# A change to a kernel

A Trainium2 kernel in Tile. Each change is traced through the code before it is run; then its result is given, and at the end why.

## The inputs

From the reference program:

~~~python
D_MODEL = 2048
BATCH = 1
SEQ = 256
DEPTH = 1
N_BRANCH = 4
BRANCH_W = 1024
POOL_W = BRANCH_W
POOL_WINDOWS = (2, 4, 8, 16)
POOL_GROUPS = len(POOL_WINDOWS)
POOL_GW = POOL_W // POOL_GROUPS
SGU_W = BRANCH_W
SGU_HEADS = 8
SGU_HD = SGU_W // SGU_HEADS
CHUNK = 128
N_Q_HEADS = 16
N_KV_HEADS = 2
Q_PER_KV = N_Q_HEADS // N_KV_HEADS
HEAD_DIM = 64
ATTN_W = N_Q_HEADS * HEAD_DIM
KV_W = N_KV_HEADS * HEAD_DIM
WINDOW = 128
BLOCK = 128
NUM_BUCKETS = 32
MAX_DISTANCE = 128
CONV_W = BRANCH_W
CONV_K = 31
ALPHA = (2 * DEPTH) ** 0.25
BETA = (8 * DEPTH) ** -0.25
LN_EPS = 1e-5
IN_SPLITS = (POOL_W, POOL_W,
             SGU_W, SGU_W, SGU_W,
             ATTN_W, KV_W, KV_W, ATTN_W,
             2 * CONV_W, CONV_W,
             N_BRANCH * D_MODEL)
D_IN = sum(IN_SPLITS)
SPLIT_POINTS = [int(p) for p in np.cumsum(IN_SPLITS)[:-1]]
MEM_LEN = 256
EPS = 1e-6
NEG = -1e30
BIG = 1e30
NSA_HEADS = 8
NSA_KV_HEADS = 2
NSA_GROUP = NSA_HEADS // NSA_KV_HEADS
NSA_DK = 128
def setup_inputs(seed=0):
    out = dict(first_inputs(seed))
    for name, value in second_inputs(seed + 1).items():
        if name != "x":
            out[name + "_2"] = value
    return out
def setup_inputs(seed=0):
    import zlib
    import numpy as np
    out = dict(_drawn_inputs(seed))
    spreads = {}
    factors = {'pool_scale': 5.426,
     'sgu_ln_g': 8.0,
     'sgu_ln_b': 8.0,
     'sgu_b': 4.556,
     'attn_sinks': 8.0,
     'rel_bias': 4.983,
     'conv_b': 8.0,
     'conv_ln_g': 6.306,
     'conv_ln_b': 6.868,
     'g_q_2': 3.012,
     'g_kc_2': 7.906,
     'g_ks_2': 5.666,
     'g_kw_2': 5.455,
     'b_gk_2': 3.682,
     'g_gla_out_2': 3.175,
     'g_cross_2': 8.0,
     'g_mem_2': 8.0,
     'g_cq_2': 8.0,
     'g_ck_2': 8.0,
     'g_ffn_2': 8.0}
    for name, (base, spread) in spreads.items():
        noise = np.random.default_rng([zlib.crc32(name.encode()), seed]).standard_normal(out[name].shape)
        drawn = base * np.exp(spread * noise) if base else spread * noise
        out[name] = jnp.asarray(drawn.astype(out[name].dtype))
    for name, factor in factors.items():
        out[name] = (out[name] * factor).astype(out[name].dtype)
    return out
~~~

## The kernel

This version passes the check below. Parts that the changes do not touch are left out, as marked.

~~~python
import math
import itertools
from contextlib import ExitStack
import concourse.bass as bass
import concourse.tile as tile
from concourse import mybir
from concourse.masks import make_identity
from concourse._compat import with_exitstack
F32 = mybir.dt.float32
F32R = mybir.dt.float32r
BF16 = mybir.dt.bfloat16
AF = mybir.ActivationFunctionType
ALU = mybir.AluOpType
AX = mybir.AxisListType
PSUM = bass.MemoryType.PSUM
P = 128
T = 256
D = 2048
W = 1024
DFF = 5632
NFF = DFF // P
CONV_K = 31
ALPHA = 2 ** 0.25
LN_EPS = 1e-5
EPS = 1e-6
NCMP = 15
TM = 552
@with_exitstack
def tile_two_blocks(ctx: ExitStack, tc: tile.TileContext, a: dict, out, parts=(1, 2)):
    nc = tc.nc
    V, S, PE, G = nc.vector, nc.scalar, nc.tensor, nc.gpsimd
    cst = ctx.enter_context(tc.tile_pool(name="cst", bufs=1))
    st = ctx.enter_context(tc.tile_pool(name="st", bufs=3))
    ev = ctx.enter_context(tc.tile_pool(name="ev", bufs=4))
    sm = ctx.enter_context(tc.tile_pool(name="sm", bufs=4))
    pacc = ctx.enter_context(tc.tile_pool(name="pacc", bufs=2, space=PSUM))
    pps = ctx.enter_context(tc.tile_pool(name="pps", bufs=4, space=PSUM))
    ident = cst.tile([P, P], F32, name="ident")
    make_identity(nc, ident)
    ones = cst.tile([P, P], F32, name="ones")
    V.memset(ones, 1.0)
    eps = cst.tile([P, 3], F32, name="eps")
    V.memset(eps[:, 0:1], LN_EPS)
    V.memset(eps[:, 1:2], EPS)
    V.memset(eps[:, 2:3], EPS * P)
    def hi(offset=5000):
        return tc.high_priority(offset=offset)
    chains = []
    def chain(g):
        if next(g, chains) is not chains:
            chains.append(g)
        return g
    def tick():
        for g in list(chains):
            if next(g, chains) is chains:
                chains.remove(g)
    def finish(*gs):
        for g in gs or list(chains):
            for _ in g:
                pass
            if g in chains:
                chains.remove(g)
    def load_half(src, n=1024, cuts=1):
        wf = st.tile([P, 1024], F32, name="wf", bufs=4)
        wh = st.tile([P, 1024], F32R, name="wh")
        wl = st.tile([P, 1024], F32R, name="wl")
        with hi():
            for c in range(cuts):
                sl = slice(c * n // cuts, (c + 1) * n // cuts)
                nc.sync.dma_start(wf[:, sl], src[:, sl])
                S.copy(wh[:, sl], wf[:, sl])
                V.tensor_sub(wl[:, sl], wf[:, sl], wh[:, sl].bitcast(F32))
        return wh, wl
    def load_w(src):
        return [load_half(src[:, 0:1024]), load_half(src[:, 1024:2048])]
    def split(dst, src):
        S.copy(dst[:, :, 0:T], src)
        V.tensor_sub(dst[:, :, T:2 * T], src, dst[:, :, 0:T].bitcast(F32))
    def new_acc():
        return pacc.tile([P, 2, 512], F32, name="acc")
    def ps_tile():
        return pps.tile([P, 512], F32, name="ps")
    def cm_block(acc, e, w, nk, x, k0=0, first=True, last=True):
        wh, wl, o = w
        for k in range(nk):
            lhs = slice(o + k * P, o + (k + 1) * P)
            begin, end = first and k == 0, last and k == nk - 1
            if not end:
                PE.matmul(acc[:, e, :], lhsT=wh[:, lhs], rhs=x(k0 + k), start=begin, stop=False)
                PE.matmul(acc[:, e, 0:T], lhsT=wl[:, lhs], rhs=x(k0 + k)[:, 0:T], start=False, stop=False)
            else:
                PE.matmul(acc[:, e, 0:T], lhsT=wl[:, lhs], rhs=x(k0 + k)[:, 0:T], start=False, stop=False)
                PE.matmul(acc[:, e, :], lhsT=wh[:, lhs], rhs=x(k0 + k), start=begin, stop=True)
    def cm_pair(srcs, x, pre=None):
        acc = new_acc()
        for i in range(2):
            for e, src in enumerate(srcs):
                wh, wl = pre if pre is not None and (i, e) == (0, 0) else load_half(src[:, 1024 * i:1024 * (i + 1)])
                cm_block(acc, e, (wh, wl, 0), 8, x, k0=8 * i, first=i == 0, last=i == 1)
                tick()
        return acc
    def cm_sum(dst, acc, n=2):
        lo = ev.tile([P, 2, T], F32, name="lo", bufs=2)
        with hi():
            S.copy(lo[:, :n, :], acc[:, :n, T:2 * T])
            return V.tensor_add(dst, acc[:, :n, 0:T], lo[:, :n, :])
    def tm_part(acc, src, g0, g1, nk, n, x):
        for g in range(g0, g1):
            wh, wl = load_half(src(g // 2)[:, (g % 2) * 2 * n:(g % 2 + 1) * 2 * n], 2 * n)
            for kk in range(2):
                k = g * 2 + kk
                cols = slice(kk * n, (kk + 1) * n)
                for h in range(2):
                    xh = x(k)[:, h * P:(h + 1) * P]
                    xl = x(k)[:, T + h * P:T + (h + 1) * P]
                    PE.matmul(acc[:, h, :n], lhsT=xh, rhs=wh[:, cols], start=k == 0, stop=False)
                    PE.matmul(acc[:, h, :n], lhsT=xh, rhs=wl[:, cols], start=False, stop=False)
                    PE.matmul(acc[:, h, :n], lhsT=xl, rhs=wh[:, cols], start=False, stop=k == nk - 1)
            tick()
    def tm_chunk(src, nk, n, x):
        acc = new_acc()
        tm_part(acc, src, 0, nk // 2, nk, n, x)
        return acc
    def rsqrt(dst, src, bias, scale):
        S.activation(dst, src, AF.Sqrt, bias=bias, scale=scale)
        V.reciprocal(dst, dst)
    def bc(ap, n):
        return ap.unsqueeze(2).to_broadcast([ap.shape[0], ap.shape[1], n])
    def bc_mid(ap, n):
        return ap.unsqueeze(1).to_broadcast([ap.shape[0], n, ap.shape[1]])
    act = ctx.enter_context(tc.tile_pool(name="act", bufs=2))
    rbp = ctx.enter_context(tc.tile_pool(name="rbp", bufs=1))
    x16 = ctx.enter_context(tc.tile_pool(name="x16", bufs=1))
    mkv = ctx.enter_context(tc.tile_pool(name="mkv", bufs=1))
    yact_ctx = ExitStack()
    ctx.enter_context(yact_ctx)
    yact = yact_ctx.enter_context(tc.tile_pool(name="yact", bufs=2))
    def act_pair(pool, name):
        t = [pool.tile([P, 8, 512], F32R, name=name) for _ in range(2)]
        return t, (lambda k: t[k // 8][:, k % 8, :])
    def row_bc(pool, name, src, n, **kw):
        t = pool.tile([P, n], F32, name=name, **kw)
        nc.sync.dma_start(t, src.partition_broadcast(P))
        return t
    def block1():
        with ExitStack() as c1:
            sd = c1.enter_context(tc.tile_pool(name="sd", bufs=3))
            s8 = c1.enter_context(tc.tile_pool(name="s8", bufs=4))
            def s8t():
                return s8.tile([P, 8, T], F32, name="s8")
            pv = mkv.tile([P, 280], F32, name="cv")
            xt, x = act_pair(act, "xa")
            pre = None
            for q in range(8):
                xs = ev.tile([P, 2, T], F32, name="ev")
# ... lines 156 to 163 left out
            def sec(col, j, pre=None):
                b = col // P + 2 * j
                return cm_pair([a["win"][b], a["win"][b + 1]], x, pre)
            def silu_sec(col, pre=None, after=None):
                g = s8t()
                for j in range(4):
                    acc = sec(col, j, pre if j == 0 else None)
                    sl = slice(2 * j, 2 * j + 2)
                    cm_sum(g[:, sl, :], acc)
                    sg = ev.tile([P, 2, T], F32, name="ev")
                    S.activation(sg, g[:, sl, :], AF.Sigmoid)
                    last = V.tensor_mul(g[:, sl, :], g[:, sl, :], sg)
                    if after is not None:
                        after(last, j)
                return g
            def yt():
                t = yact.tile([P, 8, 512], F32R, name="ya")
                return t, (lambda k: t[:, k, :])
            ga = silu_sec(1024, pre)
            mixt, mixx = yt()
            with tc.tile_pool(name="poolp", bufs=1) as pp:
                inv = row_bc(pp, "inv", a["inv"], 64).rearrange("p (g t) -> p g t", g=4)
                for hf in range(2):
                    ap = pp.tile([P, 4, 272], F32, name="ap", bufs=2)
# ... lines 188 to 191 left out
                    b0 = pp.tile([P, 4, 272], F32, name="b0")
                    b1 = pp.tile([P, 4, 272], F32, name="b1")
# ... lines 194 to 202 left out
                    for o, s in got:
                        gi = 2 * hf + o // 2
                        m = ev.tile([P, 2, T], F32, name="ev")
# ... lines 206 to 210 left out
            lnr = s8.tile([P, 2, W], F32, name="s8")
            nc.sync.dma_start(lnr[:, 0, :], a["sgu_ln_g"].partition_broadcast(P))
            nc.sync.dma_start(lnr[:, 1, :], a["sgu_ln_b"].partition_broadcast(P))
            sw = s8.tile([P, 2, 8, P], F32, name="s8")
# ... lines 215 to 218 left out
            v = s8.tile([P, 2, W], F32, name="s8")
            vv = mkv.tile([P, 2, P], F32, name="ck")
            for n in range(3):
                acc = tm_chunk(lambda g: a["wvv"][n, g], 16, 384, x)
                with hi():
                    if n < 2:
# ... lines 225 to 228 left out
            for h in range(2):
                bs = sm.tile([P, 2, 6], F32, name="bs")
                mv = sm.tile([P, 2], F32, name="mv")
                for i in range(2):
                    V.bn_stats(bs[:, i, :], v[:, h, i * 512:(i + 1) * 512])
                V.bn_aggr(mv, bs)
                rsqrt(mv[:, 1:2], mv[:, 1:2], eps[:, 0:1], 1.0)
                V.tensor_scalar(v[:, h, :], v[:, h, :], mv[:, 0:1], mv[:, 1:2], op0=ALU.subtract, op1=ALU.mult)
                V.tensor_mul(v[:, h, :], v[:, h, :], lnr[:, 0, :])
                V.tensor_add(v[:, h, :], v[:, h, :], lnr[:, 1, :])
            ug = silu_sec(4096)
            yat, ya = yt()
            pw = load_w(a["poolw"])
            for g in range(4):
# ... lines 243 to 246 left out
                t = ev.tile([P, 2, T], F32, name="ev")
# ... lines 248 to 251 left out
            for j in range(4):
                acc = sec(2048, j)
                t = ev.tile([P, 2, T], F32, name="ev")
# ... lines 255 to 257 left out
            for j in range(4):
# ... lines 259 to 265 left out
                sp = ev.tile([P, 2, T], F32, name="ev")
                V.tensor_add(sp.rearrange("p e (n t) -> p e n t", n=2), psv.rearrange("p e (n t) -> p e n t", n=2),
                             sw[:, 1, 2 * j:2 * j + 2, :].unsqueeze(2).to_broadcast([P, 2, 2, P]))
                V.tensor_mul(sp, sp, ug[:, 2 * j:2 * j + 2, :])
                split(ybt[:, 2 * j:2 * j + 2, :], sp)
            c2 = ExitStack()
            c1.enter_context(c2)
            cp = c2.enter_context(tc.tile_pool(name="cp", bufs=1))
            glu = cp.tile([P, 8, 286], F32, name="glu")
            V.memset(glu[:, :, 0:30], 0.0)
            cy = s8t()
            for j in range(4):
                sg = ev.tile([P, 2, T], F32, name="ev")
                cm_sum(sg, sec(8448, j))
                S.activation(sg, sg, AF.Sigmoid)
                t = ev.tile([P, 2, T], F32, name="ev")
                cm_sum(t, sec(7424, j))
                V.tensor_mul(glu[:, 2 * j:2 * j + 2, 30:], t, sg)
            taps = iter([(c, k) for c in range(8) for k in range(CONV_K)])
            def conv(last, n):
                with tc.issue_after(last.ins):
                    for c, k in itertools.islice(taps, n):
                        y, w = cy[:, c, :], cw[:, c, k:k + 1]
                        if k == 0:
                            V.tensor_scalar(y, glu[:, c, 0:T], w, cb[:, c:c + 1], op0=ALU.mult, op1=ALU.add)
                        else:
                            V.scalar_tensor_tensor(y, glu[:, c, k:k + T], w, y, op0=ALU.mult, op1=ALU.add)
            gd = silu_sec(9472, after=lambda last, j: conv(last, 8))
            merged = x16.tile([P, 16, T], F32, name="x16")
            def merge(i, y, first=False, after=None):
                for j in range(8):
                    g = ev.tile([P, 2, T], F32, name="ev")
                    cm_sum(g, sec(10496 + i * D, j))
                    S.activation(g, g, AF.Sigmoid)
                    acc = new_acc()
                    for e, (wh, wl) in enumerate(load_w(a["wbr"][i, j])):
                        cm_block(acc, e, (wh, wl, 0), 8, y)
                    p = ev.tile([P, 2, T], F32, name="ev")
                    cm_sum(p, acc)
                    m = merged[:, 2 * j:2 * j + 2, :]
                    if first:
                        last = V.tensor_mul(m, g, p)
                    else:
                        V.tensor_mul(p, p, g)
                        last = V.tensor_add(m, m, p)
                    if after is not None:
                        after(last, j)
            merge(0, ya, first=True, after=lambda last, j: conv(last, 14))
            ap_ = c2.enter_context(tc.tile_pool(name="ap", bufs=2))
            kT = ev.tile([P, T], F32, name="ev")
            kd = ap_.tile([P, 2, T], F32, name="kd", bufs=1)
            sink = row_bc(ap_, "sink", a["sinks"], 16, bufs=1)
            acc = cm_pair([a["win"][6144 // P]], x)
            cm_sum(kT.unsqueeze(1), acc, n=1)
            V.tensor_copy(kd[0:64, 0, :], kT[0:64, :])
            V.tensor_copy(kd[64:128, 1, :], kT[64:128, :])
            nc.sync.dma_start(kd[64:128, 0, :], kT[0:64, :])
            nc.sync.dma_start(kd[0:64, 1, :], kT[64:128, :])
            qT = s8t()
            for j in range(4):
                conv(cm_sum(qT[:, 2 * j:2 * j + 2, :], sec(5120, j)), 10)
            gc = silu_sec(6400, after=lambda last, j: conv(last, 10))
            yct, yc = yt()
            def weights(b):
                kv = b // 4
                bt = ap_.tile([P, 2, T], F32, name="bt")
                nc.sync.dma_start(bt, a["bias"][:, 2 * b:2 * b + 2, :])
                G.affine_select(out=bt, in_=bt, pattern=[[0, 2], [-1, T]], compare_op=ALU.is_ge, fill=-1e30,
                                base=P, channel_multiplier=1)
                G.affine_select(out=bt, in_=bt, pattern=[[0, 2], [1, T]], compare_op=ALU.is_ge, fill=-1e30,
                                base=-1, channel_multiplier=-1)
                pr = ap_.tile([P, 2, 384], F32, name="pr")
                for hh in range(2):
                    rows = slice(64 * hh, 64 * hh + 64)
                    ps = ps_tile()
                    PE.matmul(ps[:, 0:P], lhsT=qT[rows, b, 0:P], rhs=kd[rows, kv, 0:P], start=True, stop=True)
                    PE.matmul(ps[:, P:384], lhsT=qT[rows, b, P:T], rhs=kd[rows, kv, :], start=True, stop=True)
                    V.scalar_tensor_tensor(pr[:, hh, 0:P], ps[:, 0:P], 0.125, bt[:, hh, P:T], op0=ALU.mult, op1=ALU.add)
                    V.scalar_tensor_tensor(pr[:, hh, P:384], ps[:, P:384], 0.125, bt[:, hh, :], op0=ALU.mult, op1=ALU.add)
                stt = sm.tile([P, 4, 4], F32, name="stt")
                m, l, es = stt[:, 0, :], stt[:, 1, :], stt[:, 2, :]
                m2 = m.rearrange("p (h n) -> p h n", h=2)
                sk = bc(sink[:, 2 * b:2 * b + 2], 2)
                V.tensor_reduce(m2[:, :, 0:1], pr[:, :, 0:P], axis=AX.X, op=ALU.max)
                V.tensor_reduce(m2[:, :, 1:2], pr[:, :, P:384], axis=AX.X, op=ALU.max)
                V.tensor_tensor(m2, m2, sk, op=ALU.max)
                V.tensor_sub(es.rearrange("p (h n) -> p h n", h=2), sk, m2)
                V.tensor_scalar_mul(m, m, -1.0)
                S.activation(es, es, AF.Exp)
                for hh in range(2):
                    for n, sl in enumerate((slice(0, P), slice(P, 384))):
                        i = 2 * hh + n
                        S.activation(pr[:, hh, sl], pr[:, hh, sl], AF.Exp, bias=m[:, i:i + 1], accum_out=l[:, i:i + 1])
                V.tensor_add(l, l, es)
                V.reciprocal(l, l)
                for hh in range(2):
                    for n, sl in enumerate((slice(0, P), slice(P, 384))):
                        i = 2 * hh + n
                        V.tensor_scalar_mul(pr[:, hh, sl], pr[:, hh, sl], l[:, i:i + 1])
                return pr
            def attention():
                prs = {0: weights(0)}
                yield
                for b in range(8):
                    kv = b // 4
                    if b < 7:
                        prs[b + 1] = weights(b + 1)
                    yield
                    yield
                    pr = prs.pop(b)
                    pts = []
                    for hh in range(2):
                        pt = ps_tile()
                        for n in range(3):
                            PE.transpose(pt[:, n * P:(n + 1) * P], pr[:, hh, n * P:(n + 1) * P], ident)
                        pts.append(ap_.tile([P, 384], F32, name="pts"))
                        S.copy(pts[hh], pt[:, :384])
                    yield
                    po = ps_tile()
                    for hh in range(2):
                        o = po[64 * hh:64 * hh + 64, 0:T]
                        PE.matmul(o, lhsT=vv[:, 0, kv * 64:kv * 64 + 64], rhs=pts[hh][:, 0:T], start=True, stop=False)
                        PE.matmul(o[:, P:T], lhsT=vv[:, 1, kv * 64:kv * 64 + 64], rhs=pts[hh][:, T:384], start=False,
                                  stop=True)
                    yo = ap_.tile([P, 1, T], F32, name="yo", bufs=1)
                    V.tensor_mul(yo[:, 0, :], po[:, 0:T], gc[:, b, :])
                    split(yct[:, b:b + 1, :], yo)
                    yield
                    yield
            att = chain(attention())
            merge(1, yb, after=lambda last, j: conv(last, 4))
            finish(att)
            ydt, yd = yt()
            t = sd.tile([P, T], F32, name="sd")
            V.tensor_reduce(t, cy.rearrange("p c t -> p t c"), axis=AX.X, op=ALU.add)
            ps = ps_tile()
            PE.matmul(ps[:, 0:T], lhsT=ones, rhs=t, start=True, stop=True)
            V.scalar_tensor_tensor(cy, bc_mid(ps[:, 0:T], 8), -1.0 / W, cy, op0=ALU.mult, op1=ALU.add)
            ps = ps_tile()
            for j in range(4):
                sq = sd.tile([P, 2, T], F32, name="sd")
                S.activation(sq, cy[:, 2 * j:2 * j + 2, :], AF.Square)
                V.tensor_add(sq[:, 0, :], sq[:, 0, :], sq[:, 1, :])
                PE.matmul(ps[:, 0:T], lhsT=ones, rhs=sq[:, 0, :], start=j == 0, stop=j == 3)
            rs = sd.tile([P, T], F32, name="sd")
            rsqrt(rs, ps[:, 0:T], eps[:, 0:1], 1.0 / W)
            for j in range(4):
                sl = slice(2 * j, 2 * j + 2)
                V.tensor_mul(cy[:, sl, :], cy[:, sl, :], bc_mid(rs, 2))
                for c in (2 * j, 2 * j + 1):
                    V.tensor_scalar(cy[:, c, :], cy[:, c, :], cg[:, c:c + 1], cbb[:, c:c + 1], op0=ALU.mult, op1=ALU.add)
                sg = sd.tile([P, 2, T], F32, name="sd")
                S.activation(sg, cy[:, sl, :], AF.Sigmoid)
                V.tensor_mul(sg, sg, cy[:, sl, :])
                V.tensor_mul(sg, sg, gd[:, sl, :])
                split(ydt[:, sl, :], sg)
            merge(2, yc)
            mt = [yact.tile([P, 8, 512], F32R, name="ya") for _ in range(2)]
            def merged_split(last, j):
                with hi():
                    split(mt[j // 4][:, (2 * j) % 8:(2 * j) % 8 + 2, :], merged[:, 2 * j:2 * j + 2, :])
            merge(3, yd, after=merged_split)
        return lambda k: mt[k // 8][:, k % 8, :]
    def out_proj(x1, wname, nk, y, alpha=None, done=None):
        accs = {}
        ng = nk // 2
        order = [(0, 0, ng // 2), (1, 0, ng // 2), (0, ng // 2, ng), (1, ng // 2, ng), (2, 0, ng), (3, 0, ng)]
        for n, g0, g1 in order:
            if g0 == 0:
                accs[n] = new_acc()
            acc = accs[n]
            tm_part(acc, lambda g: a[wname][n, g], g0, g1, nk, 512, y)
            if g1 < ng:
                continue
            sl = slice(n * 512, (n + 1) * 512)
            with hi():
                if alpha is None:
                    for h in range(2):
                        V.tensor_add(x1[:, h, sl], x1[:, h, sl], acc[:, h, :])
                else:
                    V.scalar_tensor_tensor(x1[:, :, sl], x1[:, :, sl], alpha, acc, op0=ALU.mult, op1=ALU.add)
            if done is not None:
                done(n, sl)
    def late_rms(pool, xin, g, dst):
        ss = sm.tile([P, 2, 4], F32, name="lss", bufs=1)
        rb = rbp.tile([P, T], F32, name="lrb")
        def done(n, sl):
            with hi():
                xg = pool.tile([P, 2, 512], F32, name="lxg", bufs=2)
                V.tensor_mul(xg, xin[:, :, sl], bc_mid(g[:, sl], 2))
                for q in range(2):
                    ps = ps_tile()
                    for e in range(2):
                        for h in range(2):
                            PE.transpose(ps[:, e * T + h * P:e * T + (h + 1) * P],
                                         xg[:, h, (2 * q + e) * P:(2 * q + e + 1) * P], ident)
                    k = 4 * n + 2 * q
                    split(dst[k // 8][:, k % 8:k % 8 + 2, :], ps.rearrange("p (e t) -> p e t", e=2))
                for h in range(2):
                    S.activation(xg[:, h, :], xin[:, h, sl], AF.Square, accum_out=ss[:, h, n:n + 1])
        def fin():
            with hi():
                r = sm.tile([P, 2], F32, name="lr")
                V.tensor_reduce(r, ss, axis=AX.X, op=ALU.add)
                rsqrt(r, r, eps[:, 1:2], 1.0 / D)
                t = ev.tile([P, 2, P], F32, name="ev")
                ps = ps_tile()
                for h in range(2):
                    V.tensor_scalar_mul(t[:, h, :], ones, r[:, h:h + 1])
                    PE.matmul(ps[:, h * P:(h + 1) * P], lhsT=t[:, h, :], rhs=ident, start=True, stop=True)
                V.tensor_copy(rb, ps[:, 0:T])
            return rb
        return done, fin
    def rms_to(xin, gname, dst):
        with tc.tile_pool(name="rn", bufs=2) as rp:
            g = row_bc(rp, "grow", a[gname], D, bufs=1)
            hr = []
            for h in range(2):
                r = rp.tile([P, D], F32, name="hrow")
                ss = sm.tile([P, 1], F32, name="ss")
                S.activation(r, xin[:, h, :], AF.Square, accum_out=ss)
                rsqrt(ss, ss, eps[:, 1:2], 1.0 / D)
                V.scalar_tensor_tensor(r, xin[:, h, :], ss, g, op0=ALU.mult, op1=ALU.mult)
                hr.append(r)
# ... lines 490 to 496 left out
    def chan_rms(xT, g, n):
        for o in range(0, n, 512):
            w = min(512, n - o)
            sq = ev.tile([P, 512], F32, name="ev")
            S.activation(sq[:, :w], xT[:, o:o + w], AF.Square)
            yield
            ps = ps_tile()
            PE.matmul(ps[:, :w], lhsT=ones, rhs=sq[:, :w], start=True, stop=True)
            r = ev.tile([P, 512], F32, name="ev")
            rsqrt(r[:, :w], ps[:, :w], eps[:, 1:2], 1.0 / P)
            V.scalar_tensor_tensor(xT[:, o:o + w], xT[:, o:o + w], g, r[:, :w], op0=ALU.mult, op1=ALU.mult)
    def query_rms(acc, qT, j, g, ss, rb=None):
        t = qT[:, 2 * j:2 * j + 2, :]
        cm_sum(t, acc)
        if rb is not None:
            V.tensor_mul(t, t, bc_mid(rb, 2))
        sq = ev.tile([P, 2, T], F32, name="ev")
        S.activation(sq, t, AF.Square)
        yield
        pq = ps_tile()
        for e in range(2):
            for h in range(2):
                c = 2 * e + h
                PE.matmul(pq[:, c:c + 1], lhsT=sq[:, e, h * P:(h + 1) * P], rhs=ones[:, 0:1], start=True, stop=True)
        V.tensor_copy(ss[:, 4 * j:4 * j + 4], pq[:, 0:4])
        V.tensor_scalar_mul(t, t, g)
    pv2 = cst.tile([P, 6], F32, name="pv2")
    ck = mkv.tile([P, 4, T], F32, name="ck")
    cv = mkv.tile([P, 2, 512], F32, name="cv")
    def memory_norm():
        nc.sync.dma_start(pv2, a["pv2"])
        ht, hx = act_pair(act, "xa")
        with tc.tile_pool(name="mem", bufs=1) as mp:
            mem = mp.tile([P, 2, D], F32, name="mem")
            nc.sync.dma_start(mem, a["mem"])
            rms_to(mem, "g_mem", ht)
        return hx
    def memory_kv(hx):
        for j in range(2):
            acc = cm_pair([a["wck"][2 * j], a["wck"][2 * j + 1]], hx)
            cm_sum(ck[:, 2 * j:2 * j + 2, :], acc)
            chain(chan_rms(ck[:, 2 * j:2 * j + 2, :].rearrange("p h t -> p (h t)"), pv2[:, 5:6], 512))
        acc = tm_chunk(lambda g: a["wcv"][0, g], 16, 512, hx)
        S.copy(cv, acc)
        finish()
    def mixers(x1):
        ht, hx = act_pair(yact, "ya")
        with hi():
            rms_to(x1, "g_mix", ht)
        with ExitStack() as c2:
            t8 = c2.enter_context(tc.tile_pool(name="t8", bufs=1))
            gates = t8.tile([P, 2, 24], F32, name="gates")
            bg = row_bc(t8, "bg", a["b_gate"], 24)
            valid = t8.tile([P, 2], F32, name="valid")
            nc.sync.dma_start(valid, a["valid"])
            kl = t8.tile([P, 4, T], F32, name="kl")
            la = t8.tile([P, 2, 2, 512], F32R, name="la")
            lm = t8.tile([P, 7, P], BF16, name="lm")
            mm = t8.tile([P, 9, P], F32R, name="mm")
            xk = t8.tile([P, 4, P], F32, name="xk")
            dq = t8.tile([P, 8], F32, name="dq")
            ssg = t8.tile([P, 8], F32, name="ssg")
            aT = t8.tile([17, T], F32, name="aT")
            ks = t8.tile([P, 4, T], F32, name="ks")
            vc = t8.tile([NCMP, 2, P], F32, name="vc")
            qT = t8.tile([P, 8, T], F32, name="qT")
            rq = t8.tile([P, 16], F32, name="rq")
            kcT = t8.tile([P, 2 * NCMP], F32, name="kcT")
            dist = t8.tile([P, T], F32, name="dist")
            tm = t8.tile([P, 2, TM], F32, name="tm")
            blh = act.tile([P, 2, 32, 60], F32R, name="xa")
            vr = act.tile([P, 2, 2, W], F32, name="xa")
            vl, rl = vr[:, 0], vr[:, 1]
            vs, vw = tm[:, :, 40:296], tm[:, :, 296:552]
            gv = gates.rearrange("p n (h c) -> p c h n", c=3)
            def sec(b):
                return cm_pair([a["win2"][b], a["win2"][b + 1]], hx)
            for n in range(2):
                acc = tm_chunk(lambda g: a["wtm"][n, g], 16, 276, hx)
                with hi():
                    S.copy(tm[:, :, n * 276:(n + 1) * 276], acc[:, :, :276])
            nc.sync.dma_start(dist, a["dist"])
            for q in range(2):
                t = ev.tile([P, 512], F32, name="ev")
# ... lines 581 to 583 left out
            for q in range(3):
                t = ev.tile([P, 384], F32, name="ev")
# ... lines 586 to 594 left out
            with tc.tile_pool(name="cs", bufs=1) as cs:
                pe = cs.tile([P, 2, 32], F32, name="pe")
                nc.sync.dma_start(pe, a["peT"])
                wc2 = cs.tile([P, 2, 2, P], F32, name="wc2")
                nc.sync.dma_start(wc2, a["wc2"])
                two = cs.tile([60, 30], F32, name="two")
                V.tensor_add(two, ident[0:60, 0:30], ident[0:60, 30:60])
                kc = cs.tile([P, 4, T], F32, name="kc")
                blk = cs.tile([P, 32, 30], F32, name="blk")
                wgk = cs.tile([17, 512], F32, name="wgk")
                nc.sync.dma_start(wgk, a["wgk"])
                for h in range(2):
                    ps = ps_tile()
                    PE.matmul(ps, lhsT=aT[:, h * P:(h + 1) * P], rhs=wgk, start=True, stop=True)
                    t = ev.tile([P, 512], F32, name="ev")
# ... lines 610 to 639 left out
                def compressed(i):
                    hid2 = cs.tile([60, 256], F32, name="hid2")
# ... lines 642 to 644 left out
                    hid = cs.tile([30, 256], F32, name="hid")
                    S.activation(hid, ps[0:30, 0:256], AF.Sigmoid)
                    V.tensor_mul(hid, hid, ps[0:30, 0:256])
                    yield
                    ps = ps_tile()
                    for k in range(2):
                        PE.transpose(ps[:, k * 30:(k + 1) * 30], hid[:, k * P:(k + 1) * P], ident[0:30, 0:30])
                    hT = cs.tile([P, 2, 30], F32, name="hT")
                    V.tensor_copy(hT, ps[:, 0:60].rearrange("p (k n) -> p k n", k=2))
                    yield
                    ps = ps_tile()
                    if i == 0:
                        for k in range(2):
                            PE.matmul(ps[:, 0:30], lhsT=wc2[:, 0, k, :], rhs=hT[:, k, :], start=k == 0, stop=k == 1)
                        V.tensor_copy(kcT, ps[:, 0:30])
                        yield from chan_rms(kcT, pv2[:, 1:2], 30)
                    else:
                        for h in range(2):
# ... lines 663 to 666 left out
                def queries(j):
                    chain(query_rms(sec(2 * j), qT, j, pv2[:, 0:1], rq))
                def keys(j):
                    cm_sum(ks[:, 2 * j:2 * j + 2, :], sec(8 + 2 * j))
                    chain(chan_rms(ks[:, 2 * j:2 * j + 2, :].rearrange("p h t -> p (h t)"), pv2[:, 2 + j:3 + j], 512))
                def compress():
                    for i in range(2):
                        for g in range(8):
                            yield
                            hidden(i, g)
                        yield
                        yield from compressed(i)
                cc = chain(compress())
                for j in range(4):
                    queries(j)
                for j in range(2):
                    keys(j)
                finish()
            nb = c2.enter_context(tc.tile_pool(name="nb", bufs=2))
            mixn = nb.tile([P, 2, 8, P], F32, name="mixn", bufs=1)
            ssn = nb.tile([P, 16], F32, name="ssn", bufs=1)
            cb = nb.tile([P, 16, NCMP], F32, name="cb", bufs=1)
            nc.sync.dma_start(cb, a["cbias"])
            pc = nb.tile([P, 16, NCMP], F32, name="pc", bufs=1)
            rsqrt(rq, rq, eps[:, 2:3], 1.0)
            ps = ps_tile()
            psv = ps[:, 0:16 * NCMP].rearrange("p (c n) -> p c n", c=16)
            for c in range(16):
                kv = c // 8
                PE.matmul(psv[:, c, :], lhsT=qT[:, c // 2, (c % 2) * P:(c % 2 + 1) * P],
                          rhs=kcT[:, kv * NCMP:(kv + 1) * NCMP], start=True, stop=True)
            V.tensor_mul(pc, psv, bc(rq, NCMP))
            V.tensor_add(pc, pc, cb)
            mc = sm.tile([P, 16], F32, name="mc", bufs=1)
# ... lines 701 to 709 left out
            def weights(j, c, bh):
                e, n = c // 2, c % 2
                h, kv, nk = 2 * j + e, j // 2, P * (n + 1)
                ps = ps_tile()
                sv = ps[:, 0:2 * nk].rearrange("p (s k) -> p s k", s=2)
                for s in range(2):
                    PE.matmul(sv[:, s, :], lhsT=qT[:, h, n * P:(n + 1) * P], rhs=ks[:, 2 * s + kv, 0:nk],
                              start=True, stop=True)
                pr = nb.tile([P, 2, T], F32, name="pr")
                V.scalar_tensor_tensor(pr[:, :, 0:nk], sv, rq[:, 4 * j + c:4 * j + c + 1], bc_mid(bh[:, T - nk:T], 2),
                                       op0=ALU.mult, op1=ALU.add)
                stt = sm.tile([P, 2, 2], F32, name="st2")
                m, l = stt[:, 0, :], stt[:, 1, :]
                V.tensor_reduce(m, pr[:, :, 0:nk], axis=AX.X, op=ALU.max, negate=True)
                for s in range(2):
                    S.activation(pr[:, s, 0:nk], pr[:, s, 0:nk], AF.Exp, bias=m[:, s:s + 1], accum_out=l[:, s:s + 1])
                V.reciprocal(l, l)
                V.tensor_mul(l, l, gv[:, 1:3, h, n])
                for s in range(2):
                    V.tensor_scalar_mul(pr[:, s, 0:nk], pr[:, s, 0:nk], l[:, s:s + 1])
                return pr
            def sparse():
                prs = {}
                def begin(c):
                    if c % 2 == 0:
                        bh = prs["bh"] = nb.tile([P, T], F32, name="bh", bufs=1)
                        G.tensor_scalar_mul(bh, dist, 2.0 ** -(c // 2 + 1))
                    prs[c] = weights(c // 4, c % 4, prs["bh"])
                begin(0)
                yield
                for i in range(16):
                    j, c = i // 4, i % 4
                    n, kv = c % 2, j // 2
                    if c == 0:
                        pcT = nb.tile([NCMP, 4, P], F32, name="pcT", bufs=1)
# ... lines 745 to 749 left out
                    if i < 15:
                        begin(i + 1)
                    pr = prs.pop(i)
                    pt = ps_tile()
                    for s in range(2):
# ... lines 755 to 757 left out
                    pts = nb.tile([P, 512], F32, name="pts")
                    S.copy(pts[:, :2 * P * (n + 1)], pt[:, :2 * P * (n + 1)])
                    yield
                    o = po[:, c * P:(c + 1) * P]
                    PE.matmul(o, lhsT=pcT[:, c, :], rhs=vc[:, kv, :], start=True, stop=False)
# ... lines 763 to 767 left out
                    if c == 3:
                        pov = po.rearrange("p (e n d) -> p n e d", e=2, n=2)
                        V.tensor_copy(mixn[:, :, 2 * j:2 * j + 2, :], pov)
                        S.activation(pov, pov, AF.Square)
                        V.tensor_reduce(ssn.rearrange("p (n h) -> p n h", n=2)[:, :, 2 * j:2 * j + 2], pov, axis=AX.X,
                                        op=ALU.add)
                    yield
                rsqrt(ssn, ssn, eps[:, 1:2], 1.0 / P)
                mv_ = mixn.rearrange("p n h d -> p (n h) d")
                V.tensor_mul(mv_, mv_, bc(ssn, P))
                V.tensor_mul(mv_, mv_, bc_mid(gno, 16))
            gno = row_bc(nb, "gno", a["g_nsa_out"], P, bufs=1)
            sp = chain(sparse())
            for j in range(2):
                cm_sum(kl[:, 2 * j:2 * j + 2, :], sec(20 + 2 * j))
            for n in range(2):
                acc = tm_chunk(lambda g: a["wvr"][n, g], 16, 512, hx)
                with hi():
                    S.copy(vl[:, :, n * 512:(n + 1) * 512], acc)
            finish(sp)
            ql = t8.tile([P, 4, T], F32, name="ks")
            for j in range(2):
                t = ql[:, 2 * j:2 * j + 2, :]
                cm_sum(t, sec(16 + 2 * j))
                S.mul(t, t, P ** -0.5)
            gx = act.tile([P, 4096], F32, name="xa")
            og = gx[:, 2048:].rearrange("p (n h d) -> p n h d", n=2, h=4)
            ps = ps_tile()
            for j in range(2):
                t = ev.tile([P, 2, T], F32, name="ev")
                V.tensor_mul(t, ql[:, 2 * j:2 * j + 2, :], kl[:, 2 * j:2 * j + 2, :])
                for e in range(2):
                    for n in range(2):
                        c = (2 * j + e) * 2 + n
                        PE.matmul(ps[:, c:c + 1], lhsT=t[:, e, n * P:(n + 1) * P], rhs=ones[:, 0:1], start=True, stop=True)
            V.tensor_copy(dq, ps[:, 0:8])
            X = gx[:, 0:2048].rearrange("p (l h t) -> p l h t", l=8, h=2)
            def factors(j, n):
                for e in range(2):
                    h = 2 * j + e
                    for q in range(2):
                        ps = ps_tile()
                        for r in range(2):
# ... lines 811 to 813 left out
                        S.activation(X[:, 4 * q:4 * q + 4, e, :], ps.rearrange("p (l t) -> p l t", l=4), AF.Exp)
                qh = ql[:, 2 * j:2 * j + 2, n * P:(n + 1) * P]
                kh = kl[:, 2 * j:2 * j + 2, n * P:(n + 1) * P]
                if n == 0:
# ... lines 818 to 826 left out
            def levels(j, n):
                ats = []
                for e in range(2):
                    h = 2 * j + e
                    at = nb.tile([P, 2, P], F32, name="at")
# ... lines 832 to 846 left out
            def outputs(j, n, ats):
                for e, at in enumerate(ats):
# ... lines 849 to 857 left out
                    jk = ev.tile([P, 512], F32, name="ev")
                    S.activation(jk[:, 0:256], og[:, n, h, :], AF.Square, accum_out=ssg[:, 4 * n + h:4 * n + h + 1])
            def linear():
                factors(0, 0)
                yield
                for i in range(4):
                    yield
                    ats = levels(i // 2, i % 2)
                    if i < 3:
                        factors((i + 1) // 2, (i + 1) % 2)
                    yield
                    outputs(i // 2, i % 2, ats)
                    yield
                rsqrt(ssg, ssg, eps[:, 1:2], 1.0 / 256)
                ov = og.rearrange("p n h d -> p (n h) d")
                V.tensor_mul(ov, ov, bc(ssg, 256))
                V.tensor_mul(ov, ov, bc_mid(ggo, 8))
            ggo = nb.tile([P, 512], F32, name="pts")[:, 0:256]
            nc.sync.dma_start(ggo, a["g_gla_out"].partition_broadcast(P))
            chain(linear())
            def to_hl(dst, src):
                for j in range(4):
                    with hi():
                        ps = ps_tile()
                        for e in range(2):
                            for n in range(2):
                                PE.transpose(ps[:, e * T + n * P:e * T + (n + 1) * P], src(n, 2 * j + e), ident)
                        split(dst[:, 2 * j:2 * j + 2, :], ps.rearrange("p (e t) -> p e t", e=2))
            accs = [new_acc(), new_acc()]
            for g in range(2):
                for n in range(2):
                    tm_part(accs[n], lambda q: a["wvr"][2 + n, q], 4 * g, 4 * g + 4, 16, 512, hx)
            finish()
            mt, mx = act_pair(yact, "ya")
            to_hl(mt[0], lambda n, h: mixn[:, n, h, :])
            of = og.rearrange("p n h d -> p n (h d)")
            for n in range(2):
                with hi():
                    S.copy(rl[:, :, n * 512:(n + 1) * 512], accs[n])
                    for h in range(2):
                        sl = slice(n * 512, (n + 1) * 512)
                        sg = ev.tile([P, 512], F32, name="ev")
                        S.activation(sg, rl[:, h, sl], AF.Sigmoid)
                        V.tensor_mul(of[:, h, sl], of[:, h, sl], rl[:, h, sl])
                        V.tensor_mul(of[:, h, sl], of[:, h, sl], sg)
            to_hl(mt[1], lambda n, h: of[:, n, h * P:(h + 1) * P])
        return mx
    def cross(x1, ynsa):
        xt, xx = act_pair(act, "xa")
        cr_ctx = ExitStack()
        yact_ctx.enter_context(cr_ctx)
        cr = cr_ctx.enter_context(tc.tile_pool(name="cr", bufs=2, reuse_waits="tile"))
        g = row_bc(cr, "grow", a["g_cross"], D, bufs=1)
        done, fin = late_rms(cr, x1, g, xt)
        out_proj(x1, "wout2", 16, ynsa, done=done)
        rb = fin()
        cq = cr.tile([P, 4, T], F32, name="cq", bufs=1)
        rq = cr.tile([P, 8], F32, name="rcq", bufs=1)
        ot = cr.tile([P, 4, 512], F32R, name="ot", bufs=1)
        prs = {}
        def scores(h):
            ps = ps_tile()
            sv = ps.rearrange("p (n m) -> p n m", n=2)
            for n in range(2):
                PE.matmul(sv[:, n, :], lhsT=cq[:, h, n * P:(n + 1) * P], rhs=ck[:, h, :], start=True, stop=True)
            stt = sm.tile([P, 2, 2], F32, name="st2")
            m, l = stt[:, 0, :], stt[:, 1, :]
            V.tensor_reduce(m, sv, axis=AX.X, op=ALU.max, negate=True)
            V.tensor_mul(m, m, rq[:, 2 * h:2 * h + 2])
            prs[h] = pr = cr.tile([P, 2, T], F32, name="cpr")
            for n in range(2):
                S.activation(pr[:, n, :], sv[:, n, :], AF.Exp, bias=m[:, n:n + 1], scale=rq[:, 2 * h + n:2 * h + n + 1],
                             accum_out=l[:, n:n + 1])
            V.reciprocal(l, l)
            for n in range(2):
                V.tensor_scalar_mul(pr[:, n, :], pr[:, n, :], l[:, n:n + 1])
        def values(h):
            pr = prs[h]
            pt = ps_tile()
            for n in range(2):
                for k in range(2):
                    PE.transpose(pt[:, k * T + n * P:k * T + (n + 1) * P], pr[:, n, k * P:(k + 1) * P], ident)
            pts = cr.tile([P, 2, T], F32, name="cpts")
            S.copy(pts, pt.rearrange("p (k t) -> p k t", k=2))
            po = ps_tile()
            for k in range(2):
                PE.matmul(po[:, 0:T], lhsT=cv[:, k, h * P:(h + 1) * P], rhs=pts[:, k, :], start=k == 0, stop=k == 1)
            split(ot[:, h:h + 1, :], po[:, 0:T].unsqueeze(1))
        for j in range(2):
            finish(chain(query_rms(cm_pair([a["wcq"][2 * j], a["wcq"][2 * j + 1]], xx), cq, j, pv2[:, 4:5], rq, rb)))
            rsqrt(rq[:, 4 * j:4 * j + 4], rq[:, 4 * j:4 * j + 4], eps[:, 2:3], 1.0)
            scores(2 * j)
            if j == 1:
                values(1)
            scores(2 * j + 1)
            values(2 * j)
        values(3)
        ht, hx = act_pair(act, "xa")
        g = row_bc(cr, "grow", a["g_ffn"], D, bufs=1)
        done, fin = late_rms(cr, x1, g, ht)
        out_proj(x1, "wco", 4, lambda k: ot[:, k, :], done=done)
        return hx, fin()
    def ffn(x1, hx, rb):
        with tc.tile_pool(name="ffp", bufs=1, reuse_waits="tile") as fp:
            ff = fp.tile([P, NFF, 512], F32R, name="ff")
            rb2 = bc_mid(rb, 2)
            for j in range(NFF // 2):
                g = ev.tile([P, 2, T], F32, name="ev")
                cm_sum(g, cm_pair([a["wgu"][2 * j], a["wgu"][2 * j + 1]], hx))
                V.tensor_mul(g, g, rb2)
                S.activation(g, g, AF.Silu)
                u = ev.tile([P, 2, T], F32, name="ev")
                cm_sum(u, cm_pair([a["wgu"][NFF + 2 * j], a["wgu"][NFF + 2 * j + 1]], hx))
                V.tensor_mul(u, u, rb2)
                V.tensor_mul(u, u, g)
                split(ff[:, 2 * j:2 * j + 2, :], u)
            def store(n, sl):
                for h, q in enumerate((nc.sync, nc.scalar)):
                    q.dma_start(out[h * P:(h + 1) * P, sl], x1[:, h, sl])
            out_proj(x1, "wdown", NFF, lambda k: ff[:, k, :],
                     done=store)
    if 1 in parts:
        y = block1()
        hm = memory_norm() if 2 in parts else None
        x1 = x16.tile([P, 2, D], F32, name="x16")
        nc.sync.dma_start(x1, a["x"])
        bs = sm.tile([P, 2, 4, 6], F32, name="bs8", bufs=1)
        def stats(n, sl):
            with hi():
                for h in range(2):
                    V.bn_stats(bs[:, h, n, :], x1[:, h, sl])
        with tc.tile_pool(name="lnp", bufs=1) as lp:
# ... lines 990 to 994 left out
            with hi():
                for h in range(2):
                    mv = sm.tile([P, 2], F32, name="mv")
                    V.bn_aggr(mv, bs[:, h])
                    rsqrt(mv[:, 1:2], mv[:, 1:2], eps[:, 0:1], 1.0)
                    V.tensor_scalar(x1[:, h, :], x1[:, h, :], mv[:, 0:1], mv[:, 1:2], op0=ALU.subtract, op1=ALU.mult)
                    V.tensor_mul(x1[:, h, :], x1[:, h, :], lg)
                    V.tensor_add(x1[:, h, :], x1[:, h, :], lb)
    else:
        x1 = x16.tile([P, 2, D], F32, name="x16")
# ... lines 1005 to 1009 left out
    y = mixers(x1)
    hx, rb = cross(x1, y)
    yact_ctx.close()
    ffn(x1, hx, rb)
def _layout(i):
    import numpy as np
# ... lines 1016 to 1018 left out
    def cm(w):
        k, n = w.shape
        return c(w.reshape(k // P, P, n // P, P).transpose(2, 1, 0, 3)).reshape(n // P, P, k)
    def tm(w, n):
        k, m = w.shape
        return c(w.reshape(k // 512, 4, P, m // n, n).transpose(3, 0, 2, 1, 4)).reshape(m // n, k // 512, P, 4 * n)
    def rows(w):
        return c(w.reshape(2, P, -1).transpose(1, 0, 2))
    def chan(w):
        return w.reshape(-1, P).T
# ... lines 1029 to 1059 left out
    for n, m in (("g_mix", "g_mix_2"), ("g_mem", "g_mem_2"), ("g_cross", "g_cross_2"), ("g_ffn", "g_ffn_2"),
                 ("b_gate", "b_nsa_gate_2"), ("g_nsa_out", "g_nsa_out_2"), ("g_gla_out", "g_gla_out_2")):
        o[n] = f[m][0]
    o["pv2"] = c(np.stack([f[n + "_2"][0] for n in ("g_q", "g_kc", "g_ks", "g_kw", "g_cq", "g_ck")], 1))
    o["peT"] = c(np.stack([f["pe_k_2"][0].T, f["pe_v_2"][0].T], 1))
    o["wc1"] = c(np.stack([f["w_ck1_2"][0], f["w_cv1_2"][0]]).reshape(2, 4, 8, P, 256).transpose(0, 1, 3, 2, 4)
# ... lines 1066 to 1068 left out
    o["wout2"] = tm(f["w_out_2"][0], 512)
    o["wcq"], o["wck"], o["wcv"] = cm(f["w_cq_2"][0]), cm(f["w_ck_2"][0]), tm(f["w_cv_2"][0], 512)
    o["wco"] = tm(f["w_co_2"][0], 512)
    o["wgu"] = cm(f["w_gu_2"][0])
# ... lines 1073 to 1096 left out
def kernel(**inputs):
    import numpy as _np
    import concourse.bacc as _bacc
    import concourse.tile as _tile
    from concourse import mybir as _mybir
    from concourse.bass_utils import run_bass_kernel_spmd as _run
    nc = _bacc.Bacc("TRN2", target_bir_lowering=False, num_devices=1)
    arrays, args = {}, {}
    for name, v in _layout(inputs).items():
        arrays[f"in_{name}_dram"] = v = _np.ascontiguousarray(v)
        args[name] = nc.dram_tensor(f"in_{name}_dram", v.shape, _mybir.dt.from_np(v.dtype), kind="ExternalInput").ap()
    out = nc.dram_tensor("out_0_dram", (T, D), F32, kind="ExternalOutput").ap()
# ... lines 1109 to 1113 left out
~~~

## The check

Each version is built for the chip and then run in the instruction-level simulator with its race detector on. The run must end, and the outputs must be finite and agree with the reference within bounds. A version can fail by a data race, a semaphore race, a deadlock, NaN or inf, wrong values, a read of memory that it has not written, or a refusal by the build. The simulator fills memory that was never written with NaN and refuses most reads of bytes that still belong to an earlier tile. Tile gives a tile its slot at its first write; tiles of one tag take their slots in the order in which the code first writes them, while other ready work may be reordered; a deadlock over slots is found when the kernel is built.

## Change 1, to the kernel above

~~~diff
--- before.py
+++ after.py
@@ -324,7 +324,6 @@
             qT = s8t()
             for j in range(4):
                 conv(cm_sum(qT[:, 2 * j:2 * j + 2, :], sec(5120, j)), 10)
-            gc = silu_sec(6400, after=lambda last, j: conv(last, 10))
             yct, yc = yt()
             def weights(b):
                 kv = b // 4
@@ -363,9 +362,13 @@
                         i = 2 * hh + n
                         V.tensor_scalar_mul(pr[:, hh, sl], pr[:, hh, sl], l[:, i:i + 1])
                 return pr
+            prs = {}
+            def gate_part(last, j):
+                conv(last, 10)
+                if j == 2:
+                    prs[0] = weights(0)
+            gc = silu_sec(6400, after=gate_part)
             def attention():
-                prs = {0: weights(0)}
-                yield
                 for b in range(8):
                     kv = b // 4
                     if b < 7:
@@ -392,9 +395,9 @@
                     split(yct[:, b:b + 1, :], yo)
                     yield
                     yield
-            att = chain(attention())
+            chain(attention())
             merge(1, yb, after=lambda last, j: conv(last, 4))
-            finish(att)
+            finish()
             ydt, yd = yt()
             t = sd.tile([P, T], F32, name="sd")
             V.tensor_reduce(t, cy.rearrange("p c t -> p t c"), axis=AX.X, op=ALU.add)
@@ -784,12 +787,12 @@
                 acc = tm_chunk(lambda g: a["wvr"][n, g], 16, 512, hx)
                 with hi():
                     S.copy(vl[:, :, n * 512:(n + 1) * 512], acc)
-            finish(sp)
-            ql = t8.tile([P, 4, T], F32, name="ks")
+            ql = rl[:, 0, :].rearrange("p (h t) -> p h t", h=4)
             for j in range(2):
                 t = ql[:, 2 * j:2 * j + 2, :]
                 cm_sum(t, sec(16 + 2 * j))
                 S.mul(t, t, P ** -0.5)
+            finish(sp)
             gx = act.tile([P, 4096], F32, name="xa")
             og = gx[:, 2048:].rearrange("p (n h d) -> p n h d", n=2, h=4)
             ps = ps_tile()
@@ -943,19 +946,22 @@
             for k in range(2):
                 PE.matmul(po[:, 0:T], lhsT=cv[:, k, h * P:(h + 1) * P], rhs=pts[:, k, :], start=k == 0, stop=k == 1)
             split(ot[:, h:h + 1, :], po[:, 0:T].unsqueeze(1))
+        def heads(j, acc):
+            yield from query_rms(acc, cq, j, pv2[:, 4:5], rq, rb)
+            rsqrt(rq[:, 4 * j:4 * j + 4], rq[:, 4 * j:4 * j + 4], eps[:, 2:3], 1.0)
+            yield
+            scores(2 * j)
+            scores(2 * j + 1)
+            yield
+            values(2 * j)
+            values(2 * j + 1)
         for j in range(2):
-            finish(chain(query_rms(cm_pair([a["wcq"][2 * j], a["wcq"][2 * j + 1]], xx), cq, j, pv2[:, 4:5], rq, rb)))
-            rsqrt(rq[:, 4 * j:4 * j + 4], rq[:, 4 * j:4 * j + 4], eps[:, 2:3], 1.0)
-            scores(2 * j)
-            if j == 1:
-                values(1)
-            scores(2 * j + 1)
-            values(2 * j)
-        values(3)
+            chain(heads(j, cm_pair([a["wcq"][2 * j], a["wcq"][2 * j + 1]], xx)))
         ht, hx = act_pair(act, "xa")
         g = row_bc(cr, "grow", a["g_ffn"], D, bufs=1)
         done, fin = late_rms(cr, x1, g, ht)
         out_proj(x1, "wco", 4, lambda k: ot[:, k, :], done=done)
+        finish()
         return hx, fin()
     def ffn(x1, hx, rb):
         with tc.tile_pool(name="ffp", bufs=1, reuse_waits="tile") as fp:
~~~

### Trace

**Step 1. The hunks, in the diff's order.**
- Hunk 1 removes `gc = silu_sec(6400, ...)` from its place before `yct, yc = yt()`. It touches tag `s8`.
- Hunk 2 adds a block-level `prs`, a `gate_part` that calls `weights(0)` at `j == 2`, and `gc` after `weights`. It drops `prs = {0: weights(0)}` and one `yield` from `attention`. It touches tags `bt`, `pr`, `ps`, `stt`.
- Hunk 3 changes `finish(att)` to `finish()`.
- Hunk 4 makes `ql` a view of `rl[:, 0, :]` instead of a tile of tag `ks`, and moves `finish(sp)` after the two `sec(16 + 2 * j)` trips.
- Hunk 5 adds the generator `heads(j, acc)`. Both heads groups are chained, not finished, and `finish()` stands after `out_proj(x1, "wco", ...)`. It touches `cq`, `rcq`, `ot`, `cpr`, `cpts`, `ps`.

**Step 2. Early `weights(0)`.** Does it read anything not yet written? It reads `qT`, filled by the four `conv(cm_sum(qT...` trips above, and `kd` and `sink`, written before `qT`. `gc` is not read in `weights`; it is first read in `V.tensor_mul(yo[:, 0, :], po[:, 0:T], gc[:, b, :])`, and `attention` is chained after `gc` is bound. Tag `s8` is still first written in the order `qT`, `gc`. `yct` is first written only at `split(yct[:, b:b + 1, :], yo)`, so calling `yt()` earlier alters no slot order.

**Step 3. Trips of `attention`.** Tag `pr` has two slots. Trip b=0 makes `weights(1)`, so `pr` 0 and 1 are live; after two yields `prs.pop(0)` is transposed. Trip b=1 makes `weights(2)`, which reuses the slot of `pr` 0, whose last readers are those transposes. A middle trip, b=4, makes `pr` 5 after the transposes of `pr` 3. At b=7 no new one is made and `pr` 7 is popped. No slot waits on later work, since each reuse follows its last reader in the code.

The taps are 32 + 112 + 40 + 40 + 32 = 256 offered against 8·31 = 248, so the convolution is complete before `cy` is reduced.

**Step 4. `finish()` in block1.** Could it drain something extra? The only printed `chain` call in `block1` is the one on `attention()`, so it drains that generator alone.

**Step 5. `ql` in `rl`.** `rl[:, 0, :]` is [128, 1024], and 4·256 = 1024, so the rearrangement holds. `vr` is [P, 2, 2, W]; `vl` is index 0 and `rl` index 1, hence the `vl` copies and `ql` share no bytes. `cm_sum` and `S.mul` write `ql` before `V.tensor_mul(t, ql...` reads it.

Does the later `S.copy(rl[:, :, n * 512:(n + 1) * 512], accs[n])` overwrite `ql` too early? By the `finish()` above it all of `linear()` has been emitted, so its reads precede the copy in the code and Tile orders the write after them. Parts of `factors`, `levels` and `outputs` are left out; nothing is concluded from them.

Moving `finish(sp)` is safe for `ks`: the scores still read `ks`, but `ql` no longer takes that tag's single slot. `ggo`, which takes tag `pts`, is still made after `finish(sp)`.

**Step 6. `heads(0)`.** `chain(heads(0, ...))` runs to the yield in `query_rms`: `cm_sum`, the `rb` product, `Square`. `cm_pair` for j=1 ticks 2·2 = 4 times:
- tick 1: the `pq` matmuls, copy to `rq`, scaling by `g`, `rsqrt`;
- tick 2: `scores(0)`, `scores(1)`, taking both `cpr` slots;
- tick 3: `values(0)`, `values(1)`, writing `ot[:, 0]` and `ot[:, 1]`, then the end;
- tick 4: nothing.

The columns agree: j=0 fills `rq[:, 0:4]`, and heads 0 and 1 read 0:2 and 2:4.

**Step 7. `heads(1)` against `out_proj`.** `chain(heads(1, ...))` runs its first segment only. Nothing between it and `out_proj` ticks: `act_pair`, `row_bc` and `late_rms` contain no `tick()`. `out_proj` has nk=4, so ng=2, and its order is (0,0,1), (1,0,1), (0,1,2), (1,1,2), (2,0,2), (3,0,2). In `tm_part`, `tick()` stands after the matmuls of each g, and `k = g * 2 + kk`.
- Part (0,0,1): g=0, k=0,1, reads `ot[:, 0]` and `ot[:, 1]`, both written. Its tick emits the rest of `query_rms` and `rsqrt`.
- Part (1,0,1): again k=0,1. Its tick emits `scores(2)` and `scores(3)`.
- Part (0,1,2): g=1, k=2,3, reads `ot[:, 2]` and `ot[:, 3]` through `xh` and `xl`. Only its tick, after those matmuls, emits `values(2)` and `values(3)`.

Has anything written `ot[:, 2:4]` by then? The only writer is `split(ot[:, h:h + 1, :], ...)` in `values`, and h=2 and 3 come later in the code. The tile `ot` is made once in `cross`, with `bufs=1`. Tile takes dependencies from code order, so the later splits are placed after the reads; it cannot turn them into producers. The matmuls of acc 0 for k=2 and 3 therefore read bytes that this tile has never held.

**Step 8. Could this surface as something else?** A race is closed by the same tracking: the `split` into `ot[:, 2]` waits for the reading matmuls.

A slot cycle? `pacc` has two slots, for `accs[0]` and `accs[1]`; the j=1 accumulator was already read by `cm_sum` in the first segment. `scores` and `values` need only `ps`, `cpr` and `cpts`, whose earlier readers precede them. The early matmuls wait on no `values` result, so no cycle appears.

The bytes under `ot[:, 2:4]` are either unfilled or left by an earlier tile of the pools closed before `cross`; either is an unwritten read. Parts (1,1,2), (2,0,2) and (3,0,2) come after tick 3 and read written data, so only the first 512 output columns are affected. The late `finish()` finds an empty list by then.

**Step 9. Weighing.** Steps 2 to 6 leave no fault in the printed lines. Step 7 is certain on every schedule, because the read is emitted before its writer. The forecast is a refused read of `ot[:, 2:4]` in the second half of acc 0 of the `wco` projection, ahead of any NaN reaching `x1`.

Verdict before the run: it reads memory that it has not written, or goes out of bounds (chance of passing: 3 in 100).

### Result

The version read memory that it had not written, or went out of bounds.

~~~text
RuntimeError: Attempt to read data for sbuf tensor ot_14727 (id: 2184) accessed memory that's potentially conflicting with
  - ks_10802 (line 563, id: 1597)
~~~

## Trying a fix

Step 7 found it: `ot_14727` (id 2184) is read before `values(2)` and `values(3)` write it; `ks_10802` (line 563, id 1597) is the earlier tile under those bytes. `heads(1)` needs three resumptions before part (0,1,2), gets two, and one added `tick()` keeps the overlap.

~~~diff
--- before.py
+++ after.py
@@ -961,4 +961,5 @@
         g = row_bc(cr, "grow", a["g_ffn"], D, bufs=1)
         done, fin = late_rms(cr, x1, g, ht)
+        tick()
         out_proj(x1, "wco", 4, lambda k: ot[:, k, :], done=done)
         finish()
~~~

The added tick emits the rest of `query_rms` and `rsqrt`. The ticks of parts (0,0,1) and (1,0,1) then emit the scores and the values of heads 2 and 3, so every read of `ot[:, 2:4]` follows its split. No tile is added, and `cpr` still holds two live tiles whose predecessors were read. The remaining risk is a fault hidden behind this one, such as the reuse of `rl` for `ql` beside left-out lines. Chance of passing: 91 in 100.

The patched version passed the check.

The patched version passed, so the read order was the fault in this check; it was not run on a chip. The `tick()` cures it: `values(2)` and `values(3)` now come before part (0,1,2). The rest of `query_rms` and the `rsqrt` now precede the projection in the code; the scores and values of heads 2 and 3 are still emitted inside it. Dropping the `yield` after `rsqrt` in `heads` would be another place to mend, which no run tested.

## Why change 1 failed

The rule comes from the check and from Tile's code-order tracking: a read emitted before its writer gets no dependency on it, and most reads of an earlier tile's bytes are refused, as these matmuls' read was. Before the change, `finish(chain(query_rms(...)))` and the direct calls up to `values(3)` put every `split` into `ot` before `out_proj`. By the code, a chip would multiply stale bytes into the first 512 columns of the `wco` sum (not run).

The trace in hindsight. Step 7 decided it: the order list, the tick after each g's matmuls, and `values` as the writer of `ot[:, 2:4]`. The message settles step 8's doubt between unfilled and leftover bytes: an earlier tile, `ks`, lay there. The recounts of steps 3 and 6 hold: 256 against 248, and four ticks in the j=1 `cm_pair`. Step 8's "only the first 512 output columns are affected" holds for the `wco` sum itself. One clause is false: "`scores` and `values` need only `ps`, `cpr` and `cpts`". `scores` also takes an `st2` tile of the pool `sm`; that tag has four slots whose earlier readers also come first in the code, so the conclusion that no cycle appears stands. The patched version's run, which keeps the early `weights(0)` and `ql` in `rl`, showed no second fault.

To carry over. When a finished helper becomes a chained generator, count the ticks between the chain call and each read of what it writes, including reads inside the loop whose own tick would emit the writer.
